# A change to a kernel

A Trainium2 kernel in Tile for eight cores. Each change is traced through the code before it is run; then its result is given, and at the end why.

## The reference

~~~python
import math
import jax, jax.numpy as jnp
from jax import lax
import numpy as np
D_MODEL = 1024
BATCH = 1
SEQ = 1024
DEPTH = 1
HEAD_DIM = 64
HEADS_PER_GROUP = 8
DILATED_GROUPS = ((128, 1), (512, 4), (2048, 16))
N_ATTN_HEADS = HEADS_PER_GROUP * len(DILATED_GROUPS)
ATTN_QKV_WIDTH = N_ATTN_HEADS * HEAD_DIM
ATTN_OUT_WIDTH = HEADS_PER_GROUP * HEAD_DIM
N_FOURIER_GROUPS = 4
FOURIER_GROUP_DIM = 128
FOURIER_WIDTH = N_FOURIER_GROUPS * FOURIER_GROUP_DIM
D_FF = 4 * D_MODEL
NUM_BUCKETS = 32
REL_MAX_DISTANCE = 1024
Q_OFF = 0
K_OFF = Q_OFF + ATTN_QKV_WIDTH
V_OFF = K_OFF + ATTN_QKV_WIDTH
F_OFF = V_OFF + ATTN_QKV_WIDTH
GA_OFF = F_OFF + FOURIER_WIDTH
GF_OFF = GA_OFF + D_MODEL
IN_WIDTH = GF_OFF + D_MODEL
DEEPNORM_ALPHA = (2 * DEPTH) ** 0.25
DEEPNORM_BETA = (8 * DEPTH) ** -0.25
LN_EPS = 1e-5
NEG_INF = -1e30
kernel_name = "hybrid_fourier_dilated_attn_encoder"
def _layer_norm(x, g, b):
    xf = x.astype(jnp.float32)
    mu = jnp.mean(xf, axis=-1, keepdims=True)
    var = jnp.mean(jnp.square(xf - mu), axis=-1, keepdims=True)
    return ((xf - mu) * lax.rsqrt(var + LN_EPS) * g.astype(jnp.float32) + b.astype(jnp.float32)).astype(x.dtype)
def _t5_buckets(rel):
    half = NUM_BUCKETS // 2
    ret = np.where(rel > 0, half, 0)
    n = np.abs(rel)
    max_exact = half // 2
    n_f = np.maximum(n, 1).astype(np.float32)
    large = max_exact + (np.log(n_f / max_exact) / math.log(REL_MAX_DISTANCE / max_exact) * (half - max_exact)).astype(np.int32)
    large = np.minimum(large, half - 1)
    return (ret + np.where(n < max_exact, n, large)).astype(np.int32)
def _dilated_window_attention(q, k, v, bias_table, window, dilation):
    B, S, H, Dh = q.shape
    d = dilation
    R = window // (2 * d)
    L = S // d
    nb = -(-L // R)
    Lp = nb * R
    pad = Lp - L
    def split(t):
        return t.reshape(B, L, d, H, Dh).transpose(0, 2, 3, 1, 4)
    qs = jnp.pad(split(q), ((0, 0), (0, 0), (0, 0), (0, pad), (0, 0)))
    qb = qs.reshape(B, d, H, nb, R, Dh)
    def band(t):
        t = jnp.pad(split(t), ((0, 0), (0, 0), (0, 0), (R, R + pad), (0, 0)))
        t = t.reshape(B, d, H, nb + 2, R, Dh)
        return jnp.concatenate([t[:, :, :, :-2], t[:, :, :, 1:-1], t[:, :, :, 2:]], axis=4)
    kb, vb = band(k), band(v)
    s_idx = np.arange(R)[:, None]
    t_idx = np.arange(3 * R)[None, :]
    rel = t_idx - R - s_idx
    k_pos = (np.arange(nb)[:, None] - 1) * R + np.arange(3 * R)[None, :]
    valid = (np.abs(rel)[None] <= R) & ((k_pos >= 0) & (k_pos < L))[:, None, :]
    buckets = _t5_buckets(rel * d)
    bias = jnp.transpose(bias_table[buckets].astype(jnp.float32), (2, 0, 1))
    logits = jnp.einsum('bghnqd,bghnkd->bghnqk', qb, kb).astype(jnp.float32) * (Dh ** -0.5)
    logits = logits + bias[None, None, :, None]
    logits = jnp.where(jnp.asarray(valid)[None, None, None], logits, NEG_INF)
    m = jnp.max(logits, axis=-1, keepdims=True)
    p = jnp.exp(logits - m)
    denom = jnp.sum(p, axis=-1, keepdims=True)
    out = jnp.einsum('bghnqk,bghnkd->bghnqd', p, vb.astype(jnp.float32)) / denom
    lse = (m + jnp.log(denom))[..., 0]
    out = out.reshape(B, d, H, Lp, Dh)[:, :, :, :L].transpose(0, 3, 1, 2, 4).reshape(B, S, H, Dh)
    lse = lse.reshape(B, d, H, Lp)[:, :, :, :L].transpose(0, 3, 1, 2).reshape(B, S, H)
    return out, lse
def _fourier_mix(u):
    B, S, _ = u.shape
    ug = u.astype(jnp.float32).reshape(B, S, N_FOURIER_GROUPS, FOURIER_GROUP_DIM)
    f = jnp.real(jnp.fft.fft2(ug, axes=(1, 3), norm="ortho"))
    return f.reshape(B, S, FOURIER_WIDTH).astype(u.dtype)
def _token_mixing(x, rel_bias, w_in, w_fourier_out, w_attn_out, w_out):
    B, S, _ = x.shape
    proj = jnp.einsum('bsd,de->bse', x, w_in)
    q = proj[..., Q_OFF:K_OFF].reshape(B, S, N_ATTN_HEADS, HEAD_DIM)
    k = proj[..., K_OFF:V_OFF].reshape(B, S, N_ATTN_HEADS, HEAD_DIM)
    v = proj[..., V_OFF:F_OFF].reshape(B, S, N_ATTN_HEADS, HEAD_DIM)
    u_f = proj[..., F_OFF:GA_OFF]
    gate_a = jax.nn.sigmoid(proj[..., GA_OFF:GF_OFF])
    gate_f = jax.nn.sigmoid(proj[..., GF_OFF:IN_WIDTH])
    outs, lses = [], []
    for g, (window, dilation) in enumerate(DILATED_GROUPS):
        hs = slice(g * HEADS_PER_GROUP, (g + 1) * HEADS_PER_GROUP)
        o, l = _dilated_window_attention(q[:, :, hs], k[:, :, hs], v[:, :, hs], rel_bias[:, hs], window, dilation)
        outs.append(o)
        lses.append(l)
    weights = jax.nn.softmax(jnp.stack(lses, axis=0), axis=0)[..., None]
    attn = jnp.sum(weights * jnp.stack(outs, axis=0), axis=0).reshape(B, S, ATTN_OUT_WIDTH).astype(x.dtype)
    y_attn = jnp.einsum('bse,ed->bsd', attn, w_attn_out)
    y_four = jnp.einsum('bse,ed->bsd', _fourier_mix(u_f), w_fourier_out)
    merged = gate_a * y_attn + gate_f * y_four
    return jnp.einsum('bsd,de->bse', merged, w_out)
def _sq_relu_mlp(x, w_up, b_up, w_down, b_down):
    h = jnp.square(jax.nn.relu(jnp.einsum('bsd,df->bsf', x, w_up) + b_up))
    return jnp.einsum('bsf,fd->bsd', h, w_down) + b_down
def setup_float32(seed: int = 0) -> dict:
    key = jax.random.key(0)
    ks = jax.random.split(key, 16)
    f32 = jnp.float32
    nrm = lambda k, shape, scale: jax.random.normal(k, shape, f32) * scale
    return {
        "x": nrm(ks[0], (BATCH, SEQ, D_MODEL), 1.0),
        "rel_bias": nrm(ks[1], (NUM_BUCKETS, N_ATTN_HEADS), 0.1),
        "w_in": nrm(ks[2], (DEPTH, D_MODEL, IN_WIDTH), D_MODEL ** -0.5),
        "w_fourier_out": nrm(ks[3], (DEPTH, FOURIER_WIDTH, D_MODEL), DEEPNORM_BETA * FOURIER_WIDTH ** -0.5),
        "w_attn_out": nrm(ks[4], (DEPTH, ATTN_OUT_WIDTH, D_MODEL), DEEPNORM_BETA * ATTN_OUT_WIDTH ** -0.5),
        "w_out": nrm(ks[5], (DEPTH, D_MODEL, D_MODEL), DEEPNORM_BETA * D_MODEL ** -0.5),
        "ln1_g": 1.0 + nrm(ks[6], (DEPTH, D_MODEL), 0.02),
        "ln1_b": nrm(ks[7], (DEPTH, D_MODEL), 0.02),
        "w_up": nrm(ks[8], (DEPTH, D_MODEL, D_FF), D_MODEL ** -0.5),
        "b_up": nrm(ks[9], (DEPTH, D_FF), 0.02),
        "w_down": nrm(ks[10], (DEPTH, D_FF, D_MODEL), DEEPNORM_BETA * D_FF ** -0.5),
        "b_down": nrm(ks[11], (DEPTH, D_MODEL), 0.02),
        "ln2_g": 1.0 + nrm(ks[12], (DEPTH, D_MODEL), 0.02),
        "ln2_b": nrm(ks[13], (DEPTH, D_MODEL), 0.02),
    }
def reference_float32(x, rel_bias, w_in, w_fourier_out, w_attn_out, w_out, ln1_g, ln1_b, w_up, b_up, w_down, b_down, ln2_g, ln2_b):
    h = x
    for layer in range(DEPTH):
        mix = _token_mixing(h, rel_bias, w_in[layer], w_fourier_out[layer], w_attn_out[layer], w_out[layer])
        h = _layer_norm(DEEPNORM_ALPHA * h + mix, ln1_g[layer], ln1_b[layer])
        ff = _sq_relu_mlp(h, w_up[layer], b_up[layer], w_down[layer], b_down[layer])
        h = _layer_norm(DEEPNORM_ALPHA * h + ff, ln2_g[layer], ln2_b[layer])
    return h
_drawn_inputs = setup_float32
def setup_float32(seed=0):
    import zlib
    import numpy as np
    out = dict(_drawn_inputs(seed))
    spreads = {}
    factors = {'rel_bias': 8.0,
     'w_attn_out': 3.436,
     'ln1_b': 2.766,
     'b_up': 4.658,
     'b_down': 3.946,
     'ln2_g': 2.889,
     'ln2_b': 2.747}
    for name, (base, spread) in spreads.items():
        noise = np.random.default_rng([zlib.crc32(name.encode()), seed]).standard_normal(out[name].shape)
        drawn = base * np.exp(spread * noise) if base else spread * noise
        out[name] = __import__('jax').numpy.asarray(drawn.astype(out[name].dtype))
    for name, factor in factors.items():
        out[name] = (out[name] * factor).astype(out[name].dtype)
    return out
def setup_inputs():
    return {k: jnp.asarray(v).astype(jnp.bfloat16) for k, v in setup_float32(0).items()}
def reference(**inputs):
    out = reference_float32(**{k: v.astype(jnp.float32) for k, v in inputs.items()})
    return jax.tree.map(lambda v: v.astype(jnp.bfloat16), out)
~~~

## The kernel

This version passes the check below. Parts that the changes do not touch are left out, as marked.

~~~python
import math
import numpy as np
import ml_dtypes
import concourse.bass as bass
from concourse import mybir
from concourse.masks import make_identity
BF = mybir.dt.bfloat16
F32 = mybir.dt.float32
ACT = mybir.ActivationFunctionType
OP = mybir.AluOpType
GROUPS = [list(range(8))]
ALPHA = 2.0 ** 0.25
MIX = 0.5 / ALPHA
EPS = 1e-5
NEG = -1e30
W = 384
CORES = ("core_a", "core_b", "hbm")
def input_shard_spec():
    return {
        "x": (None, None, CORES),
        "w_fourier_out": (None, None, CORES),
        "w_attn_out": (None, None, CORES),
        "w_up": (None, None, CORES),
        "b_up": (None, CORES),
        "w_down": (None, CORES, None),
    }
def _buckets(rel):
    n = np.abs(rel)
    n_f = np.maximum(n, 1).astype(np.float32)
    large = 8 + (np.log(n_f / 8) / math.log(1024 / 8) * 8).astype(np.int32)
    large = np.minimum(large, 15)
    return (np.where(rel > 0, 16, 0) + np.where(n < 8, n, large)).astype(np.int32)
def _bias_onehot():
    oh = np.zeros((33, 3, W), np.float32)
    for g, d in enumerate((1, 4, 16)):
        i = np.arange(W)
        rel = i - 192
        if g < 2:
            b, ok = _buckets(rel * d), np.abs(rel) <= 64
        else:
            b, ok = _buckets(rel // 2 * d), (rel % 2 == 0) & (np.abs(rel) <= 126)
        oh[b[ok], g, i[ok]] = 1.0
        oh[32, g, i[~ok]] = NEG
    return oh.reshape(33, 3 * W).astype(ml_dtypes.bfloat16)
def _chan_dft():
    ch = np.arange(64)[:, None]
    t = np.zeros((8, 64, 128), np.float64)
    for c in range(8):
        j = 2 * np.arange(64)[None, :] + c % 2
        a = 2 * np.pi * ((ch * j) % 128) / 128
        t[c, :, 0:64] = np.cos(a) * MIX / math.sqrt(128)
        t[c, :, 64:128] = np.sin(a) * MIX / math.sqrt(128)
    return t.reshape(8 * 64, 128).astype(ml_dtypes.bfloat16)
def _fold_sign():
    s = np.ones((8, 128), np.float32)
    s[1::2] = -1.0
    return s.reshape(1024, 1)
def _seq_dft():
    s = np.arange(512)
    a = 2 * np.pi * ((s[:, None] * s[None, :]) % 1024) / 1024
    t = np.stack([np.cos(a) / 32, np.sin(a) / 32], 0)
    return t.reshape(1024, 512).astype(ml_dtypes.bfloat16)
def _f32_consts():
    c = np.zeros((128, 198), np.float32)
    signs = ((1, -1, 1, -1), (1, 1, -1, -1), (1, -1, -1, 1))
    for n, o, at in ((32, 0, lambda b, t: 32 * b + t), (16, 131, lambda b, t: 4 * t + b)):
        for b in range(4):
            for t in range(n):
                for b2 in range(4):
                    c[at(b, t), o + at(b2, t)] = 0.25
                for j in range(3):
                    c[at(b, t), o + 4 * n + j] = signs[j][b]
    return c
def _tail_onehot():
    c = np.zeros((128, 6, 64), np.float32)
    for k in range(4):
        for p in range(128):
            c[p, k, 4 * (p % 16) + k] = 1.0
        for s in range(2):
            for u in range(16):
                c[32 * k + 16 * s + u, 4 + s, 4 * u + k] = 1.0
    return c.reshape(128, 384).astype(ml_dtypes.bfloat16)
def _red_onehot():
    c = np.zeros((128, 2, 32), np.float32)
    for s in range(2):
        for p in range(128):
            c[p, s, 16 * s + p % 16] = 1.0
    return c.reshape(128, 64).astype(ml_dtypes.bfloat16)
def _alt():
    r = np.where(np.arange(512) % 2 == 0, 1.0, -1.0) / 32
    return r.reshape(1, 512).astype(ml_dtypes.bfloat16)
def _weave(a, b):
    n, m = len(a), len(b)
    j = 0
    for i, f in enumerate(a):
        f()
        while j < m and (j + 1) * n <= (i + 1) * m:
            b[j]()
            j += 1
    for f in b[j:]:
        f()
def kernel(tc, ins, outs):
    with tc.manual_schedule():
        _kernel(tc, ins, outs)
def _kernel(tc, ins, outs):
# ... lines 106 to 116 left out
    with (
# ... lines 118 to 120 left out
        tc.tile_pool(name="dr", bufs=1, space=bass.MemoryType.DRAM) as dr,
        nc.allow_non_contiguous_dma(reason="small strided loads"),
        nc.allow_low_precision(reason="bf16 max"),
    ):
        def mm_tile(dt=F32, n=512):
            return ps.tile([128, n], dt, name="mm", tag="mm", bufs=3)
        def s_tile():
            return ps.tile([128, 512], F32, name="s", tag="s", bufs=3)
        def acc_tile():
            return ps.tile([128, 512], F32, name="acc", tag="acc", bufs=1)
        def sm_tile(shape, dt=F32):
            return ps.tile(shape, dt, name="sm", tag="sm", bufs=1)
        wz = sb.tile([128, 512], BF, name="wz")
        nc.vector.memset(wz[:], 0.0)
        def warm(n, w):
            pw = s_tile()
            for i in range(n):
                nc.tensor.matmul(pw[:, 0:w], wz[:, 0:128], wz[:, 0:w], start=True, stop=True, skip_group_check=True)
        warm(5, 512)
        w_in = ins["w_in"][0].rearrange("(k p) c -> p k c", p=128)
        tab = sb.tile([33, 3], BF, name="tab")
        nc.vector.memset(tab[32:33], 1.0)
        xk = sb.tile([128, 8, 128], BF, name="xk")
        nc.sync.dma_start(out=xk[:], in_=ins["x"][0].rearrange("(p t) d -> p t d", t=8))
        pa = nc.scalar.partition_id()
        oh = sb.tile([33, 3 * W], BF, name="oh", tag="early2")
        flip = sb.tile([128, 128], BF, name="flip")
        wq = sb.tile([128, 8, 3, 128], BF, name="wq", tag="wqh", bufs=2)
        wv = sb.tile([128, 8, 3, 64], BF, name="wv", tag="wqh", bufs=2)
        def load_qk(g, c, eng, at):
            o = 1536 * c + 512 * g
            eng.dma_start(out=wq[:, :, g, 64 * c:64 * c + 64], in_=w_in[:, :, o:o + 512][:, :, bass.ds(at * 64, 64)])
        load_qk(0, 0, nc.scalar, pa)
        load_qk(0, 1, nc.scalar, pa)
        nc.sync.dma_start(out=oh[:], in_=oh_d[:, :])
        pid = nc.sync.partition_id()
        nc.sync.dma_start(
            out=tab[0:32],
            in_=ins["rel_bias"].rearrange("b (g h) -> b g h", h=8)[:, :, bass.ds(pid, 1)].rearrange("b g o -> b (g o)"),
        )
        load_qk(1, 0, nc.sync, pid)
        load_qk(1, 1, nc.sync, pid)
        ident = sb.tile([128, 128], BF, name="ident")
        make_identity(nc, ident[:])
        V = sb.tile([128, 3, 8, 128], BF, name="V")
        Q = sb.tile([65, 3, 1024], BF, name="Q")
        K = sb.tile([65, 3, 1024], BF, name="K", tag="kk")
        nc.vector.memset(K[64:65], 1.0)
        xm = sb.tile([128, 1024], BF, name="xm")
        xT = sb.tile([128, 8, 1024], BF, name="xT", tag="xt")
        big = sb.tile([128, 8, 1024], BF, name="bigr", tag="big")
        mTs = [sb.tile([128, 2, 8, 32], BF, name=f"mTall{h}") for h in range(2)]
        hTs = [sb.tile([128, 2, 8, 256], BF, name=f"hT{h}") for h in range(2)]
        cm = tc.collective(replica_groups=GROUPS, shared_outs=[xT[:], big[:], mTs[0][:], mTs[1][:], hTs[0][:]], sems=14)
        cc = cm.__enter__()
        def send(i, dst, src, cc=cc, **kw):
            inc = cc.remote_dma_broadcast_einops(dst, src, remote_sem=cc.sems[i], **kw)
            cc.wait_inc(cc.sems[i], inc, acquire=[dst])
# ... lines 179 to 183 left out
        def evac_x(cp, a, b):
            cp(xm[:, a:b].rearrange("c (p t) -> c p t", t=8), px[:].rearrange("c (t p) -> c p t", t=8)[:, a // 8:b // 8, :])
# ... lines 186 to 189 left out
        evac_x(nc.vector.tensor_copy, 512, 1024)
        nc.vector.memset(flip[0:1, 0:1], 0.0)
        for i, a, b in ((0, 0, 128), (13, 128, 256), (1, 256, 512), (2, 512, 1024)):
            send(i, xT[:, :, a:b], xm[:, a:b], **ag)
        load_qk(2, 0, nc.sync, pid)
        load_qk(2, 1, nc.sync, pid)
        nc.sync.dma_start(out=flip[:], in_=fl_d[:, :])
        mhalf = sb.tile([128, 2], F32, name="mhalf")
        nc.gpsimd.memset(mhalf[:], -0.5)
        mvs = [sb.tile([128, 6], F32, name=f"mv{i}") for i in range(9)]
        for mv in mvs:
            nc.gpsimd.memset(mv[:, 5:6], math.sqrt(EPS))
        for mv in mvs[0:4]:
            nc.gpsimd.memset(mv[:, 5:6], math.sqrt(EPS) / ALPHA)
        mvh = [sb.tile([128, 2, 6], BF, name=f"mvh{i}") for i in range(7)]
        for i in range(7):
            root = math.sqrt(EPS) / (ALPHA if i < 4 else 1.0)
            high = float(ml_dtypes.bfloat16(root))
            nc.gpsimd.memset(mvh[i][:, 0, 5:6], high)
            nc.gpsimd.memset(mvh[i][:, 1, 5:6], root - high)
        wf = sb.tile([128, 8, 128], BF, name="wf")
        sg = sb.tile([128, 1], F32, name="sg")
        cd = sb.tile([128, 128], BF, name="cd")
        u_sb = sb.tile([128, 1024], BF, name="u_sb")
        vT = sb.tile([128, 1024], BF, name="vT")
        ue = sb.tile([128, 512], BF, name="ue", tag="ue")
        uo = sb.tile([128, 512], BF, name="uo")
        al = sb.tile([128, 512], BF, name="al")
        z1 = sb.tile([128, 64], BF, name="z1")
        mneg = sb.tile([128, 128], BF, name="mneg")
        wg = sb.tile([128, 8, 2, 128], BF, name="wg")
        sd = sb.tile([128, 2, 4, 512], BF, name="sd", tag="sdd")
        wy = sb.tile([128, 8, 128], BF, name="wy")
        wo = sb.tile([128, 8, 1024], BF, name="wo")
        xo = sb.tile([128, 2, 8, 64], BF, name="xo")
        wu = sb.tile([128, 8, 512], BF, name="wu")
        wd = sb.tile([128, 4, 1024], BF, name="wd")
        def own_order(t, g, n):
            if g == 0:
                return t[:, 512 * n:512 * n + 512]
            m = 64 if g == 2 else 128
            return t.rearrange("c (r p) -> c p r", p=2 * m)[:, m * n:m * n + m, :]
        def by_class(t, g):
            return t if g == 0 else t.rearrange("c (p r) -> c p r", r=8 if g == 2 else 4)
        def evac_qk(n, g, p):
            cp = nc.vector.tensor_copy if g == 1 and n == 0 else nc.scalar.copy
            cp(own_order(Q[0:64, g, :], g, n), by_class(p[0:64, :], g))
            cp(own_order(K[0:64, g, :], g, n), by_class(p[64:128, :], g))
        def proj_qk(n, g):
            p = mm_tile()
            def mm(k):
                nc.tensor.matmul(p[:], wq[:, k, g, :], xT[:, k, n * 512:(n + 1) * 512], start=k == 0, stop=k == 7)
                if k == 7:
                    evac_qk(n, g, p)
            return [lambda k=k: mm(k) for k in range(8)]
        def toks(t, g, i):
            if g == 0:
                return t[:, 128 * i:128 * i + 128]
            if g == 1:
                s = 512 * (i // 4) + i % 4
                return t[:, s:s + 509:4]
            return t[:, i:i + 1017:8]
        mall = sb.tile([128, 24], F32, name="mall")
        def first_pass(g, i, dst):
            if g == 0:
                lo, hi = max(0, 128 * i - 64), min(1024, 128 * i + 192)
                kk, b0 = K[0:65, 0, lo:hi], lo - (128 * i - 64)
                bias = BN[:, 0, b0:b0 + hi - lo]
                n = hi - lo
                qq = Q[0:65, 0, 128 * i:128 * i + 128]
            elif g == 1:
                h, r = divmod(i, 4)
                kk = K[0:65, 1, 256 * r + 64 * h:256 * r + 64 * h + 192]
                qq = Q[0:65, 1, 256 * r + 128 * h:256 * r + 128 * h + 128]
                bias = BN[:, 1, 64 - 64 * h:256 - 64 * h]
                n = 192
            else:
                kk, qq = K[0:65, 2, 128 * i:128 * i + 128], Q[0:65, 2, 128 * i:128 * i + 128]
                bias = BN[:, 2, 64:192]
                n = 128
            nc.tensor.matmul(dst[:, 0:n], qq, kk, start=True, stop=True, skip_group_check=True)
            c = g * 8 + i
            def reduce():
                junk = wk.tile([128, 256], BF, name="junk", tag="junk")
                nc.vector.tensor_tensor_reduce(junk[:, 0:n], dst[:, 0:n], bias, 1.0, NEG, OP.add, OP.max, mall[:, c:c + 1])
            return reduce
        def first_pass_pairs(g):
            def pair(i):
                st = s_tile()
                r0 = first_pass(g, i, st[:, 0:256])
                r1 = first_pass(g, i + 1, st[:, 256:512])
                r0()
                r1()
            return [lambda i=i: pair(i) for i in range(0, 8, 2)]
        def proj_v(g):
            p = mm_tile()
            def mm(i, k):
                nc.tensor.matmul(p[:, 64 * i:64 * i + 64], toks(xT[:, k, :], g, i), wv[:, k, g, :], start=k == 0, stop=k == 7, skip_group_check=True)
                if i == 7 and k == 7:
                    (nc.vector.tensor_copy if g else nc.scalar.copy)(V[:, g, :, 0:64], p[:].rearrange("p (i c) -> p i c", i=8))
            return [lambda i=i, k=k: mm(i, k) for i in range(8) for k in range(8)]
        def run(*lists):
            for l in lists:
                for f in l:
                    f()
        def proj_qk0(g, a, b, p):
            for k in range(8):
                nc.tensor.matmul(p[:, a:b], wq[:, k, g, :], xT[:, k, a:b], start=k == 0, stop=k == 7, skip_group_check=True)
            if b == 512:
                evac_qk(0, g, p)
        vsb = sb.tile([1, 6, W], BF, name="vsb", tag="early")
        def bias_rows():
            for i in range(3):
                p = s_tile()
                nc.tensor.matmul(p[0:1, 0:W], tab[:, i:i + 1], oh[:, i * W:(i + 1) * W], start=True, stop=True)
                nc.scalar.activation(vsb[:, i, :], p[0:1, 0:W], ACT.Copy, scale=8.0)
                nc.vector.tensor_scalar(vsb[:, 3 + i, 1:W], p[0:1, W - 1:0:-1], 8.0, None, OP.mult)
        warm(6, 512)
        pq = [mm_tile() for g in range(3)]
        bias_rows()
        for a, b in ((0, 128), (128, 256)):
            for g in range(2):
                proj_qk0(g, a, b, pq[g])
        BT = sb.tile([128, 6, 256], BF, name="BT")
        va = vsb[:]
        for i in range(6):
            nc.gpsimd.dma_start(out=BT[:, i, :], in_=bass.AP(va.tensor, va.offset + W * i + 1, [list(va.ap[0]), [1, 128], [1, 256]]))
        nc.gpsimd.memset(Q[64:65], 0.0)
        nc.gpsimd.memset(cd[64:128], 0.0)
        for t in (ue, uo, u_sb, vT):
            nc.gpsimd.memset(t[64:128], 0.0)
        for t in (al, z1, mneg):
            nc.gpsimd.memset(t[:], 0.0)
        nc.vector.memset(V[:, :, :, 64:128], 1.0)
        for g in range(2):
            proj_qk0(g, 256, 512, pq[g])
        for a, b in ((0, 128), (128, 256), (256, 512)):
            proj_qk0(2, a, b, pq[2])
        fp0, fp1, fp2 = (first_pass_pairs(g) for g in range(3))
        nc.vector.memset(wv[0:1, 0, 0, 0:1], 0.0)
        for g in range(3):
            o = 3072 + 512 * g
            nc.sync.dma_start(out=wv[:, :, g, :], in_=w_in[:, :, o:o + 512][:, :, bass.ds(pid * 64, 64)])
        nc.sync.dma_start(out=wf[:], in_=w_in[:, :, 4608:5120][:, :, bass.ds((pid // 2) * 128, 128)])
        nc.sync.dma_start(out=sg[:], in_=sg_d[bass.ds(pid * 128, 128), :])
        nc.sync.dma_start(out=cd[0:64], in_=cd_d[bass.ds(pid * 64, 64), :])
        nc.sync.dma_start(out=al[0:1], in_=al_d[:, :])
        alc = sb.tile([128, 1], BF, name="alc")
        nc.sync.dma_start(out=alc[:], in_=al_d[0:1, 0:128].rearrange("o p -> p o"))
        for f in range(2):
            nc.sync.dma_start(out=sd[:, f], in_=sd_d[512 * f:512 * f + 512, :].rearrange("(t p) s -> p t s", p=128))
        for i in range(2):
            nc.sync.dma_start(out=wg[:, :, i, :], in_=w_in[:, :, 5120 + 1024 * i:6144 + 1024 * i][:, :, bass.ds(pid * 128, 128)])
        nc.sync.dma_start(out=wy[0:64], in_=ins["w_attn_out"][0].rearrange("(r e) c -> e r c", e=64))
        for i in range(2):
            nc.sync.dma_start(
                out=wy[64:128, i:8:2, :], in_=ins["w_fourier_out"][0].rearrange("(g m p) c -> m p g c", g=4, p=2)[:, i])
        def load_wo(i):
            nc.sync.dma_start(out=wo[:, 2 * i:2 * i + 2], in_=ins["w_out"][0, 256 * i:256 * i + 256].rearrange("(k p) c -> p k c", p=128))
        fc = sb.tile([128, 198], F32, name="fc")
        nc.sync.dma_start(out=fc[:], in_=fc_d[:, :])
        fch = sb.tile([128, 131], BF, name="fch")
        run(proj_qk(1, 0))
        BN = sb.tile([128, 3, 256], BF, name="BN")
        def unflip(a, b):
            p = s_tile()
            for j in range(a, b):
                nc.tensor.matmul(p[:, 256 * (j - a):256 * (j - a) + 256], flip[:], BT[:, j, :], start=True, stop=True, skip_group_check=True)
            nc.vector.tensor_copy(BN[:, a:b, :].rearrange("p g j -> p (g j)"), p[:, 0:256 * (b - a)])
        unflip(0, 1)
        unflip(1, 2)
        unflip(2, 3)
        pp = nc.gpsimd.partition_id()
        for h in range(2):
            nc.gpsimd.tensor_copy(xo[:, h], xT[:, :, 512 * h:512 * h + 512][:, :, bass.ds(pp * 64, 64)])
        w64 = sb.tile([128, 8, 64], BF, name="w64")
        nc.gpsimd.tensor_scalar(w64[:], wf[:, :, 64:128], sg[:, 0:1], None, OP.mult)
        nc.gpsimd.tensor_tensor(w64[:], w64[:], wf[:, :, 0:64], OP.add)
        def proj_u():
            p = mm_tile()
            def mm(k):
                for n in range(2):
                    nc.tensor.matmul(p[64 * n:64 * n + 64, :], w64[:, k, :], xT[:, k, n * 512:(n + 1) * 512], start=k == 0, stop=k == 7, skip_group_check=True)
                if k == 7:
                    for n in range(2):
                        nc.scalar.copy(u_sb[0:64, 512 * n:512 * n + 512], p[64 * n:64 * n + 64, :])
            return [lambda k=k: mm(k) for k in range(8)]
        mrow = sb.tile([65, 24, 128], BF, name="mrow", tag="early")
        def negate(a, b):
            nc.vector.tensor_scalar(mneg[:, a:b], mall[:, a:b], -1.0, None, OP.mult)
        def flatten(a, b):
            pm = sm_tile([128, 128], BF)
            nc.tensor.transpose(pm[:], mneg[:], ident[:])
            mT = sb.tile([24, 128], BF, name=f"mT{a}")
            nc.vector.tensor_copy(mT[0:b], pm[0:b])
            nc.gpsimd.dma_start(out=mrow[64:65, a:b], in_=mT[a:b])
        mr0 = mrow[64:65, 0:8, :].rearrange("o a b -> o (a b)")
        mr1 = mrow[64:65, 8:16, :].rearrange("o (h r) p -> o h p r", h=2)
        mr2 = mrow[64:65, 16:24, :].rearrange("o r n -> o n r")
        mt = sb.tile([65, 1024], BF, name="mt", tag="early2")
        def union01(h):
            sl = slice(512 * h, 512 * h + 512)
            nc.vector.tensor_tensor(
                mt[64:65, sl].rearrange("o (p r) -> o p r", r=4), mr0[:, sl].rearrange("o (p r) -> o p r", r=4), mr1[:, h], OP.min)
        v0, v1, u = proj_v(0), proj_v(1), proj_u()
        _weave(proj_qk(1, 1), fp0)
# ... lines 396 to 405 left out
        union01(0)
        nc.gpsimd.memset(wo[0:1, 0, 0:1], 0.0)
        for i in range(4):
            load_wo(i)
        gb = sb.tile([128, 5, 256], BF, name="gb")
        def load_gb(i, nm):
            for c in range(4):
                nc.sync.dma_start(out=gb[32 * c:32 * c + 32, i, :], in_=ins[nm][0:1, 256 * c:256 * c + 256].to_broadcast([32, 256]))
        load_gb(0, "ln1_g")
        load_gb(1, "ln1_b")
        bu16 = sb.tile([128, 4], BF, name="bu16")
        nc.sync.dma_start(out=bu16[:], in_=ins["b_up"][0].rearrange("(m p) -> p m", p=128))
        ro = sb.tile([128, 2, 32], BF, name="ro")
# ... lines 419 to 422 left out
        to = sb.tile([128, 6, 64], BF, name="to")
        nc.sync.dma_start(out=to[:].rearrange("p s t -> p (s t)"), in_=to_d[:, :])
        gb2 = sb.tile([64, 2, 256], BF, name="gb2")
# ... lines 426 to 431 left out
        def gate(h, i):
            p = mm_tile()
            def mm(k):
                nc.tensor.matmul(p[:], wg[:, k, i, :], xT[:, k, 512 * h:512 * h + 512], start=k == 0, stop=k == 7)
            def act():
                tg = sb.tile([128, 512], BF, name=f"tg{h}{i}")
                nc.scalar.activation(tg[:], p[:], ACT.Tanh, scale=0.5)
                tgs[h, i] = tg
            return [lambda k=k: mm(k) for k in range(8)], act
        def union_max(h):
            sl = slice(512 * h, 512 * h + 512)
            nc.vector.tensor_tensor(
                Q[64:65, 0, sl].rearrange("o (n r) -> o n r", r=8), mt[64:65, sl].rearrange("o (n r) -> o n r", r=8), mr2[:, 64 * h:64 * h + 64, :], OP.min)
            nc.vector.tensor_copy(own_order(Q[64:65, 1, :], 1, h), by_class(Q[64:65, 0, sl], 1))
            nc.vector.tensor_copy(own_order(Q[64:65, 2, :], 2, h), by_class(Q[64:65, 0, sl], 2))
        tgs = {}
        aF = sb.tile([128, 1024], BF, name="aF")
        zc = sb.tile([128, 4, 64], BF, name="zc")
        zs = sb.tile([128, 4, 64], BF, name="zs")
        def fourier_channels():
            pz = mm_tile()
            for t in range(4):
                nc.tensor.matmul(pz[:, 64 * t:64 * t + 64], ue[:, 128 * t:128 * t + 128], cd[:, 0:64], start=True, stop=True, skip_group_check=True)
                nc.tensor.matmul(pz[:, 256 + 64 * t:320 + 64 * t], uo[:, 128 * t:128 * t + 128], cd[:, 64:128], start=True, stop=True, skip_group_check=True)
            pz1 = sm_tile([128, 64])
            nc.tensor.matmul(pz1[:], u_sb[:, 512:640], cd[:, 0:64], start=True, stop=True)
            nc.vector.tensor_copy(zc[:].rearrange("p t j -> p (t j)"), pz[:, 0:256])
            nc.vector.tensor_copy(zs[:].rearrange("p t j -> p (t j)"), pz[:, 256:512])
            nc.vector.tensor_copy(z1[0:1], pz1[0:1])
        eo = sb.tile([64, 512], F32, name="eo")
        def fourier_tokens():
            pf = mm_tile()
            tail = []
            def other_half():
                pe = tail[0]
                nc.vector.tensor_tensor(aF[64:128, 513:1024], pf[0:64, 511:0:-1], eo[:, 511:0:-1], OP.add)
                nc.vector.tensor_copy(aF[64:128, 512:513], pe[:])
                send(12, big[64:128, :, 512:1024], aF[64:128, 512:1024], **ag)
            def mm(t):
                nc.tensor.matmul(pf[0:64, :], zc[:, t, :], sd[:, 0, t, :], start=t == 0, stop=False, skip_group_check=True)
                nc.tensor.matmul(pf[64:128, :], zs[:, t, :], sd[:, 1, t, :], start=t == 0, stop=t == 3, skip_group_check=True)
            def last():
                nc.tensor.matmul(pf[0:64, :], z1[:], al[:], start=False, stop=True, skip_group_check=True)
                pe = sm_tile([64, 1])
                for t in range(4):
                    nc.tensor.matmul(pe[:], zc[:, t, :], alc[:], start=t == 0, stop=False)
                nc.tensor.matmul(pe[:], z1[:], al[:, 0:1], start=False, stop=True)
                nc.scalar.copy(eo[:], pf[64:128, :])
                nc.vector.tensor_tensor(aF[64:128, 0:512], pf[0:64, :], eo[:], OP.subtract)
                tail.append(pe)
                send(4, big[64:128, :, 0:512], aF[64:128, 0:512], **ag)
            return [lambda t=t: mm(t) for t in range(4)] + [last, other_half]
        def view(t, start, step, n):
            return t[:, start:start + step * (n - 1) + 1:step] if step > 1 else t[:, start:start + n]
        def banks(h):
            r, out = [], []
            for j in range(8):
                lo, hi = max(512 * h, 128 * j - 64), min(512 * h + 512, 128 * j + 192)
                if lo < hi:
                    r.append((j, lo, hi - lo, lo - (128 * j - 64)))
            while r:
                o, regs, adds = 0, [], []
                while r and o + r[0][2] <= 512:
                    j, lo, n, b0 = r.pop(0)
                    regs.append((0, j, 128 * j, lo, n, lo, 1, o))
                    adds.append((o, n, 1, BT[:, 3, b0:b0 + n]))
                    o += n
                out.append((regs, adds, o))
            for kt in range(2):
                lo, hi = max(128 * h, 128 * kt - 64), min(128 * h + 128, 128 * kt + 192)
                n, b0 = hi - lo, lo - (128 * kt - 64)
                regs = [(1, kt * 4 + rr, 256 * rr + 128 * kt, 256 * rr + lo, n, rr + 4 * lo, 4, rr * n) for rr in range(4)]
                out.append((regs, [(0, n, 4, BT[:, 4, b0:b0 + n])], 4 * n))
            regs = [(2, i, 128 * i, 128 * i + 64 * h, 64, 512 * h + i, 8, 64 * i) for i in range(8)]
            out.append((regs, [(0, 64, 8, BT[:, 5, 64 + 64 * h:128 + 64 * h])], 512))
            return out
        def second_pass(h):
            acc = acc_tile()
            bk = banks(h)
            pts = []
            def scores(bi):
                regs, adds, used = bk[bi]
                st = s_tile()
                for i, (o, n, m, bias) in enumerate(adds):
                    t = st[:, o:o + m * n].rearrange("p (m n) -> p m n", m=m)
                    nc.tensor.matmul(t, flip[:], bias.unsqueeze(1).to_broadcast([128, m, n]), start=i == 0, stop=False, skip_group_check=True)
                for i, (g, vt, k0, q0, n, s0, sp, o) in enumerate(regs):
                    nc.tensor.matmul(
                        st[:, o:o + n], K[0:65, g, k0:k0 + 128], Q[0:65, g, q0:q0 + n], start=False, stop=i == len(regs) - 1, skip_group_check=True)
                pt = wk.tile([128, 512], BF, name="pt", tag="pt", bufs=3)
                nc.scalar.activation(pt[:, 0:used], st[:, 0:used], ACT.Exp, scale=0.125)
                pts.append(pt)
            def values(bi):
                regs, adds, used = bk[bi]
                for ri, (g, vt, k0, q0, n, s0, sp, o) in enumerate(regs):
                    nc.tensor.matmul(
                        view(acc[:], s0 - 512 * h, sp, n), V[:, g, vt, :], pts[bi][:, o:o + n],
                        start=bi == 0 and ri == 0, stop=bi == len(bk) - 1 and ri == len(regs) - 1, skip_group_check=True)
            nb = len(bk)
            def step(b):
                if b < nb:
                    scores(b)
                if b >= 2:
                    values(b - 2)
            def divide():
                rec = wk.tile([64, 512], F32, name="rec", tag="rec", bufs=1)
                nc.scalar.activation(rec[:], acc[64:128, :], ACT.Ln)
                nc.scalar.activation(rec[:], rec[:], ACT.Exp, scale=-1.0)
                nc.vector.scalar_tensor_tensor(aF[0:64, 512 * h:512 * h + 512], acc[0:64, :], MIX, rec[:], OP.mult, OP.mult)
            return [lambda b=b: step(b) for b in range(nb + 2)], divide
        def merge(h):
# ... lines 543 to 547 left out
            m1 = wk.tile([128, 2, 8, 32], BF, name="m1", tag="m1", bufs=1)
            m2 = wk.tile([128, 2, 8, 32], BF, name="m2", tag="m2", bufs=1)
            mg = sb.tile([128, 2, 8, 32], BF, name=f"mg{h}")
            def part(t, q):
                return t.rearrange("p (s q t) -> p q s t", s=8, q=2)[:, q]
            for q in range(2):
                nc.vector.scalar_tensor_tensor(m1[:, q], part(tgs[h, 0][:], q), 1.0, part(ya[:], q), OP.add, OP.mult)
                nc.vector.scalar_tensor_tensor(m2[:, q], part(tgs[h, 1][:], q), 1.0, part(yf[:], q), OP.add, OP.mult)
                nc.vector.tensor_tensor(mg[:, q], m1[:, q], m2[:, q], OP.add)
                send((10 if h else 5) + q, mTs[h][:, q], mg[:, q], **a2a)
        def ln_a(r, mv, o=0, pair=False):
            st6 = ln_stats(r)
            return ln_aggr(st6, mv, o, pair)
        def ln_stats(r):
            st6 = wk.tile([128, 6], F32, name="st6", tag="st6")[0:r.shape[0]]
            nc.vector.bn_stats(st6, r)
            return st6
        def ln_aggr(st6, mv, o=0, pair=False):
            n = st6.shape[0]
            nc.vector.bn_aggr(mv[0:n, 0:2], st6)
            if not pair:
                nc.vector.tensor_tensor(mv[0:n, 2:5], mv[0:n, 0:1].to_broadcast([n, 3]), fc[0:n, o + n:o + n + 3], OP.mult)
                return mv[0:n]
            m2 = mvh[mvs.index(mv)]
            nc.vector.tensor_copy(m2[:, 0, 0:2], mv[:, 0:2])
            nc.vector.tensor_tensor(m2[:, 1, 0:2], mv[:, 0:2], m2[:, 0, 0:2], OP.subtract)
            nc.vector.tensor_tensor(
                m2[:, :, 2:5], m2[:, :, 0:1].to_broadcast([128, 2, 3]), fch[:, 128:131].unsqueeze(1).to_broadcast([128, 2, 3]), OP.mult)
            return m2
        def ln_b(mv, o=0, pst=None):
            n = mv.shape[0]
            pst = sm_tile([128, 6]) if pst is None else pst
            if len(mv.shape) == 3:
                for i in range(2):
                    nc.tensor.matmul(pst[:, 0:6], fch[:, 0:128], mv[:, i, :], start=i == 0, stop=i == 1)
                return pst[:, 0:6]
            nc.tensor.matmul(pst[0:n, 0:6], fc[0:n, o:o + n], mv, start=True, stop=True)
            return pst[0:n, 0:6]
        def ln_c(r, gs, dst, pst):
            a, b, c = ln_steps(r, gs, dst, pst)
            a()
            b()
            return c
        def ln_steps(r, gs, dst, pst, spread=None):
            n = r.shape[0]
            rstd = wk.tile([128, 1], F32, name="rstd", tag="rstd", bufs=3)[0:n]
            t = wk.tile([128, 256], F32, name="lnt", tag="lnt", bufs=3)[0:n]
            def scale():
                vv = wk.tile([128, 1], F32, name="vv", tag="vv")[0:n]
                jk = wk.tile([128, 4], F32, name="jk", tag="jk")[0:n]
                sv = wk.tile([128, 6], F32, name="sv", tag="sv")[0:n]
                nc.vector.tensor_copy(sv, pst[:, 0:6])
                if spread:
                    nc.scalar.activation(t, r, ACT.Identity, scale=-1.0, bias=sv[:, 0:1])
                    nc.gpsimd.tensor_tensor(t, t, gneg[:], OP.mult)
                nc.vector.tensor_tensor_reduce(jk, sv[:, 2:6], sv[:, 2:6], 1.0, pst[:, 1:2], OP.mult, OP.add, vv)
                if spread is not None:
                    nc.scalar.activation(rstd, vv, ACT.Ln)
                    nc.scalar.activation(rstd, rstd, ACT.Exp, scale=-0.5)
                else:
                    nc.gpsimd.tensor_tensor(rstd, vv, mhalf[0:n, 0:1], OP.pow)
            return (
                scale,
                lambda: nc.vector.scalar_tensor_tensor(t, r, pst[:, 0:1], gs[0], OP.subtract, OP.mult),
                lambda: nc.vector.scalar_tensor_tensor(dst, t, rstd[:, 0:1], gs[1], OP.mult, OP.add))
        hss = [sb.tile([128, 2, 256], BF, name=f"hs{h}") for h in range(2)]
        hls = [sb.tile([128, 2, 8, 32], BF, name=f"hl{h}") for h in range(2)]
        hb2 = sb.tile([128, 4, 256], BF, name="hb2")
        def out_proj(h, q):
            po = s_tile()
            r1s[h, q] = po[:, 0:256]
            def mm(r):
                for c in range(4):
                    nc.tensor.matmul(
                        po[32 * c:32 * c + 32, 0:256], mTs[h][:, q, r, :], wo[:, r, 256 * c:256 * c + 256],
                        start=r == 0, stop=r == 7, skip_group_check=True)
                for k in range(8 if r == 0 else 0):
                    c, o = k // 2, 128 * (k % 2)
                    nc.tensor.matmul(
                        po[32 * c:32 * c + 32, o:o + 128], xo[:, h, k, 32 * q:32 * q + 32], ident[:], start=False, stop=False, skip_group_check=True)
            return [lambda r=r: mm(r) for r in range(8)]
        r1s = {}
        def ln1_c(h, q, pst):
            return ln_c(r1s[h, q], (gb[:, 0, :], gb[:, 1, :]), hss[h][:, q, :], pst)
        def ln1_t(h, q):
            pt = mm_tile(BF, 512)
            for c in range(2):
                nc.tensor.transpose(pt[:, c * 128:(c + 1) * 128], hss[h][:, q, c * 128:(c + 1) * 128], ident[:])
            dst = hls[h][:, q].rearrange("p (b c) t -> p c b t", c=2)
            src = pt[:, 0:256].rearrange("p (c b t) -> p c b t", c=2, b=4)
            nc.vector.tensor_copy(dst, src)
        def residual2(h):
            for q in range(2):
                nc.vector.scalar_tensor_tensor(hb2[:, 2 * h + q], hss[h][:, q, :], ALPHA, gb[:, 2, :], OP.mult, OP.add)
        nc.gpsimd.memset(uo[0:64, 0:1], 0.0)
        nc.gpsimd.tensor_copy(ue[0:64, 0:1], u_sb[0:64, 0:1])
        nc.gpsimd.tensor_tensor(ue[0:64, 1:512], u_sb[0:64, 1:512], u_sb[0:64, 1023:512:-1], OP.add)
        nc.gpsimd.tensor_tensor(uo[0:64, 1:512], u_sb[0:64, 1:512], u_sb[0:64, 1023:512:-1], OP.subtract)
        union_max(0)
        pv = mm_tile()
        for k in range(8):
            for n in range(2):
                nc.tensor.matmul(pv[64 * n:64 * n + 64, :], wv[:, k, 2, :], xT[:, k, n * 512:(n + 1) * 512], start=k == 0, stop=k == 7, skip_group_check=True)
        for n in range(2):
            nc.vector.tensor_copy(own_order(vT[0:64], 2, n), by_class(pv[64 * n:64 * n + 64, :], 2))
# ... lines 653 to 658 left out
        for i in range(8):
            nc.tensor.matmul(pv2[:, 64 * i:64 * i + 64], vT[:, 128 * i:128 * i + 128], ident[:, 0:64], start=True, stop=True, skip_group_check=True)
        nc.vector.tensor_copy(V[:, 2, :, 0:64], pv2[:].rearrange("p (i c) -> p i c", i=8))
        run(steps[3:4])
# ... lines 663 to 677 left out
        bu = sb.tile([128, 4], F32, name="bu")
        nc.gpsimd.tensor_copy(bu[:], bu16[:])
        nc.gpsimd.tensor_copy(fch[:], fc[:, 0:131])
        nc.vector.memset(wu[0:1, 0, 0:1], 0.0)
        for i in range(2):
# ... lines 683 to 710 left out
        e_all = sb.tile([128, 8, 1024], BF, name="e_all", tag="xt")
        oa = sb.tile([128, 4, 8, 256], BF, name="oa", tag="big")
        dd = sb.tile([128, 4, 1024], BF, name="dd", tag="sdd")
        os_ = sb.tile([128, 4, 256], BF, name="os_")
        h1s = [sb.tile([128, 4, 512], BF, name=f"h1{h}", tag="wqh", bufs=2) for h in range(2)]
        def mlp_up(h, m, split=False):
            p0 = mm_tile()
            p1 = mm_tile() if split else None
            a = wk.tile([128, 512], BF, name="a", tag="a")
            def part(q):
                c = slice(0, 256) if split else slice(256 * q, 256 * q + 256)
                o = (p1 if split and q else p0)[:, c].rearrange("p (s r u) -> p s r u", s=2, r=8)
                for k in range(8):
                    r = hTs[h][:, q, :, 32 * k:32 * k + 32].rearrange("p r (s u) -> p s r u", s=2)
                    nc.tensor.matmul(o, wu[:, k, m * 128:(m + 1) * 128], r, start=k == 0, stop=k == 7, skip_group_check=True)
                if split:
                    nc.scalar.activation(a[:, 256 * q:256 * q + 256], (p1 if q else p0)[:, 0:256], ACT.Relu, bias=bu[:, m:m + 1])
                elif q:
                    nc.scalar.activation(a[:], p0[:], ACT.Relu, bias=bu[:, m:m + 1])
                if q:
                    nc.vector.tensor_tensor(h1s[h][:, m, :], a[:], a[:], OP.mult)
            return [lambda q=q: part(q) for q in range(2)]
        def mlp_down(cc, h, s):
            d = dd[:, s, :]
            last = h == 1 and s == 3
            j = 4 * h + s
            p0, p1 = s_tile() if j in (0, 3) else mm_tile(), acc_tile() if s % 2 else mm_tile() if j else s_tile()
            p2 = mm_tile() if last else p1
            def exchange(a, b, i):
                dst = e_all[:, j, a:b]
                inc = cc.remote_dma_broadcast_einops(dst, d[:, a:b], remote_sem=cc.sems[i], rearrange="R (S t) f -> S (R t) f", sizes={"t": 16})
                cc.wait_inc(cc.sems[i], inc, acquire=[dst])
            def mm(c, m):
                w = h1s[h][:, m, 128 * s:128 * s + 128]
                if c and last:
                    nc.tensor.matmul(p1[:, 0:256], w, wd[:, m, 512:768], start=m == 0, stop=m == 3)
                    nc.tensor.matmul(p2[:, 0:256], w, wd[:, m, 768:1024], start=m == 0, stop=m == 3)
                else:
                    nc.tensor.matmul((p1 if c else p0)[:], w, wd[:, m, 512 * c:512 * c + 512], start=m == 0, stop=m == 3)
            def first():
                nc.scalar.copy(d[:, 0:512], p0[:])
                if last:
                    exchange(0, 512, j)
            def second():
                if last:
                    nc.vector.tensor_copy(d[:, 512:768], p1[:, 0:256])
                    nc.scalar.copy(d[:, 768:1024], p2[:, 0:256])
                    exchange(512, 1024, 14)
                else:
                    (nc.scalar.copy if j in (1, 6) else nc.vector.tensor_copy)(d[:, 512:1024], p1[:])
                    exchange(0, 1024, j)
            def part(i):
                a, b = ((0, 4), (4, 5), (5, 8))[i]
                seq = ((0, 0), (0, 1), (0, 2), (1, 0), (1, 1), (1, 2), (0, 3), (1, 3)) if s == 0 else [(c, m) for c in range(2) for m in range(4)]
                for c, m in seq[a:b]:
                    mm(c, m)
                    if (c, m) == ((0, 3) if s == 0 else (1, 0)):
                        first()
                if i == 2:
                    second()
            return [lambda i=i: part(i) for i in range(3)]
        def fin_start(h, q):
            pr = s_tile()
            nc.tensor.matmul(pr[:, 0:256], ident[:], hb2[:, 2 * h + q, :], start=True, stop=False, skip_group_check=True)
            return pr
        def reduce(pr, h, s):
            for c in range(4):
                nc.tensor.matmul(
                    pr[32 * c:32 * c + 32, 0:256], ro[:, s % 2, :], e_all[:, 4 * h + s, 256 * c:256 * c + 256],
                    start=False, stop=s % 2 == 1, skip_group_check=True)
        def fin_c(h, q, pr, pst):
            return ln_steps(pr[:, 0:256], (gb[:, 3, :], gb[:, 4, :]), os_[:, 2 * h + q, :], pst)
        def fin_store(eng, h, q, a, b):
            for c in range(a, b):
                o = out[0, 512 * h:512 * h + 512, 256 * c:256 * c + 256].rearrange("(r q t) f -> q t r f", r=8, q=2)
                eng.dma_start(out=o[q], in_=oa[32 * c:32 * c + 32, 2 * h + q])
        def fin_send(cc, h, q):
            i = 2 * h + q
            if i < 2:
                send(8 + i, oa[:, i], os_[:, i, :], cc=cc, **ag)
                fin_store(nc.sync, h, q, 0, 4)
                return
            for j in range(2):
                send((10, 17)[j], oa[64 * j:64 * j + 64, i], os_[64 * j:64 * j + 64, i, :], cc=cc, **ag)
                fin_store(nc.sync, h, q, 2 * j, 2 * j + 2)
        os2 = sb.tile([64, 2, 256], BF, name="os2", tag="ue")
        gneg = sb.tile([64, 256], BF, name="gneg")
        nc.gpsimd.tensor_scalar(gneg[:], gb2[:, 0, :], -1.0, None, OP.mult)
        oa2 = oa[0:64, 3, :, :], sb.tile([64, 8, 256], BF, name="oa2", tag="kk")[:]
        def tail_start(s):
            pr = s_tile()
            nc.tensor.matmul(pr[0:64, 0:256], to[:, 4 + s, :], hb2[:, 3, :], start=True, stop=False, skip_group_check=True)
            return pr[0:64, 0:256]
        def tail_reduce(pr, s, c):
            for b in (2 * c, 2 * c + 1):
                nc.tensor.matmul(pr, to[:, b, :], e_all[:, 6 + s, 256 * b:256 * b + 256], start=False, stop=b == 3, skip_group_check=True)
        def tail_c(pr, s, pst, spread=False):
            return ln_steps(pr, (gb2[:, 0, :], gb2[:, 1, :]), os2[:, s, :], pst, spread)
# ... lines 809 to 904 left out
~~~

## The check

Each version is built for the chip and then run in the instruction-level simulator with its race detector on. The run must end, and the outputs must be finite and agree with the reference within bounds. A version can fail by a data race, a semaphore race, a deadlock, NaN or inf, wrong values, a read of memory that it has not written, or a refusal by the build. The simulator fills memory that was never written with NaN and refuses most reads of bytes that still belong to an earlier tile. Tile gives a tile its slot at its first write; tiles of one tag take their slots in the order in which the code first writes them, while other ready work may be reordered; a deadlock over slots is found when the kernel is built. The race detector takes semaphore waits and drains, with what follows from them, as order. Queue order serves between TensorE's matmuls and transposes, except in the row-tile case below; on another engine it does not order a compute instruction's write after an earlier compute instruction's read, whatever the distance. It also counts as data races, when nothing orders them, two engines on one PSUM bank and 32-partition quadrant, reads included; two matmuls from different row tiles of one tiling mode into one bank and quadrant; and two Pool instructions in which different Q7 cores both read or both write the same 16 partitions, the cores being counted from each operand's start partition. A wait on an engine's compute instruction covers its earlier compute instructions. Most reads of SBUF or PSUM bytes last written under another tensor's name are refused, padding included.

## Change 1, to the kernel above

~~~diff
--- before.py
+++ after.py
@@ -313,7 +313,7 @@
         BT = sb.tile([128, 6, 256], BF, name="BT")
         va = vsb[:]
         for i in range(6):
-            nc.gpsimd.dma_start(out=BT[:, i, :], in_=bass.AP(va.tensor, va.offset + W * i + 1, [list(va.ap[0]), [1, 128], [1, 256]]))
+            nc.gpsimd.dma_start(out=BT[:, i, :], in_=bass.AP(va.tensor, va.offset + W * i + 128, [list(va.ap[0]), [-1, 128], [1, 256]]))
         nc.gpsimd.memset(Q[64:65], 0.0)
         nc.gpsimd.memset(cd[64:128], 0.0)
         for t in (ue, uo, u_sb, vT):
~~~

### Trace

1. One hunk. In the loop `for i in range(6)`, the DMA from `vsb` to `BT[:, i, :]` on the gpsimd queue changes its source pattern: offset `W*i + 1` becomes `W*i + 128`, and the 128-count dim's step goes from 1 to -1. Destination, shape (1 x 128 x 256), tag and queue are unchanged. No semaphores or PSUM banks are touched.

2. Bytes read. `vsb` is `[1, 6, W]` with W = 384, so a row is 2304 elements. Before: element (p, j) of row i reads index `384i + 1 + p + j`, from 1 to 1+127+255 = 383. After: `384i + 128 - p + j`; the least is p=127, j=0, giving 1; the greatest is p=0, j=255, giving 383. The same set 1..383 within each row. For i=5 the maximum is 1920+383 = 2303, the last element. Nothing falls out of bounds.

3. Is every byte written? `vsb[:, i, :]` for i in 0..2 is written in full by the ScalarE activation. `vsb[:, 3+i, 1:W]` is written at 1..383 by VectorE; index 0 of rows 3..5 is unwritten, and the new pattern never reaches 0. Closed by the minimum index of 1.

4. Legality of a negative step. The source is DMA side, with partition dim `va.ap[0]` of count 1 in front, then [-1,128], [1,256]. The innermost run stays contiguous at 256 elements, so descriptors remain 128 runs of 512 bytes. The slowest non-1 dim is 128 on both sides. A negative step in a middle dim keeps the lowest address in the tensor. The Trainium skill does not say that a DMA dim may not step backwards; for engines it lists backwards steps as measured. Reads overlap, but a source may repeat.

5. Values: what did BT mean before? BT[p, i, j] = v_i[1+p+j]. `unflip` computes `flip.T @ BT[:, j, :]`, where `flip` is loaded from `fl_d`, whose definition is in left-out lines. The name, and the form of the pattern, suggest an exchange matrix: BN[p, i, j] = BT[127-p, i, j] = v_i[128 - p + j].

6. Is that needed by the passing code? In `first_pass` for g=0, `bias = BN[:, 0, b0:...]` with b0 = lo - (128i - 64), partition p being query 128i+p and column j being key 128i-64+j. So rel = key - query = j - 64 - p. `_bias_onehot` has rel = index - 192, so the needed index is 192 + j - 64 - p = 128 + j - p. This equals v[128 - p + j]. So the passing flip must be the exchange: an identity would give v[1+p+j], depending on p+j, and a sum cannot stand for a difference. The printed lines therefore determine flip as the reversal.

7. After the change BT[p, i, j] = v_i[128 - p + j], already the unflipped band. Is the reversal removed anywhere? The diff leaves `unflip` with `flip[:]`, and the second pass still has `nc.tensor.matmul(t, flip[:], bias...)` with `BT[:, 3, ...]`. So BN[p, 0, j] = BT[127-p] = v_0[1 + p + j]. Sample: p=0, j=64 (rel 0, key = query) needs v_0[128+64=192], and now takes v_0[65], where rel = -127, masked. For this query the diagonal key is masked with NEG x 8.

8. Second pass: rows 3..5 are reversed, `p[0:1, W-1:0:-1]` at index 1..383, so v_{3+i}[x] = v_i[384 - x]. Score partition p is key 128j+p, column query lo+.., column index b: query = 128j - 64 + b. rel = p + 64 - b, index 256 + p - b; v_3 index 384 - 256 - p + b = 128 - p + b. Again it needs BN-style reversal, and flip now yields v_3[1+p+b]. For p=0, b=64: needs 192, gets 65, i.e. v_0[319], rel 127, masked for g=0.

9. Does the result become NaN or inf? The scores take bias at 1+p+b; unmasked for g=0 when 1+p+b lies in 128..256. For query column b with p from 0 to 127, b=0 gives 1..128, so p=127 is unmasked; b=255 gives p=0 only. Each query still meets some unmasked keys, from blocks overlapping it. A masked weight underflows to exp of a huge negative, 0. The max row from `first_pass` uses BN at (p, j) with v_0[1+p+j], so its mask for query p keeps j in 127-p..255-p, key offset range 63-p..191-p. The second pass keeps, per key p', query offset in 63-p'..191-p'. Both say p+p' lies in 63..191: the condition is symmetric, so max and scores agree within a block. Edges clipped by `lo`/`hi` may differ, yet the denominators stay mostly positive. At group 2 the index parity condition depends on the sum likewise: even rel means 1+p+j even, so p+j odd, with half the keys still live.

10. Are denominators zero anywhere? For group 0, query p=0 of block 0 has keys p' in 63..191 live in the first pass; in the second pass, blocks 0 and 1 with b = 64+p. From block 0, b=64: 1+p'+64 in 128..256 gives p' from 63 up, live. No zero there, and a maximum over the union keeps exponents moderate.

11. Orders: the DMA's readers and writers are the same tiles, so Tile's dependencies are unaltered and no race enters.

12. The fault is certain on every schedule: the bias and window mask is mirrored, so attention picks wrong keys. The values stay finite; attention is a substantial term with `w_attn_out` scaled by 3.436 and `rel_bias` by 8. Wrong values are forecast; a builder refusal of the negative step is the smaller risk.

Verdict before the run: it gives wrong values (chance of passing: 4 in 100).

### Result

The version gave wrong values.

~~~text
AssertionError: relative error 8.787076e-02 > 2e-2
assert 0.08787076243383322 < 0.02
~~~

## Trying a fix

Steps 7 and 8 found it: relative error 8.787076e-02 over 2e-2 is the twice-reversed bias of `BN` and of `scores`. Since `BT` now arrives as the band, both matmuls that take `flip[:]` need an unreversing stationary operand; `ident` supplies it and keeps the new DMA pattern.

~~~diff
--- before.py
+++ after.py
@@ -355,5 +355,5 @@
             p = s_tile()
             for j in range(a, b):
-                nc.tensor.matmul(p[:, 256 * (j - a):256 * (j - a) + 256], flip[:], BT[:, j, :], start=True, stop=True, skip_group_check=True)
+                nc.tensor.matmul(p[:, 256 * (j - a):256 * (j - a) + 256], ident[:], BT[:, j, :], start=True, stop=True, skip_group_check=True)
             nc.vector.tensor_copy(BN[:, a:b, :].rearrange("p g j -> p (g j)"), p[:, 0:256 * (b - a)])
         unflip(0, 1)
@@ -515,5 +515,5 @@
                 for i, (o, n, m, bias) in enumerate(adds):
                     t = st[:, o:o + m * n].rearrange("p (m n) -> p m n", m=m)
-                    nc.tensor.matmul(t, flip[:], bias.unsqueeze(1).to_broadcast([128, m, n]), start=i == 0, stop=False, skip_group_check=True)
+                    nc.tensor.matmul(t, ident[:], bias.unsqueeze(1).to_broadcast([128, m, n]), start=i == 0, stop=False, skip_group_check=True)
                 for i, (g, vt, k0, q0, n, s0, sp, o) in enumerate(regs):
                     nc.tensor.matmul(
~~~

With `ident`, `BN[p, i, j]` and the score bias both become v_i[128 - p + j], the values that the passing kernel had. `ident` has the shape and dtype of `flip` and is written earlier by `make_identity`. No tile, bank or semaphore is added; `flip` stays loaded but unread at the printed places. The remaining risk is a reader of `BT` or `flip` in a left-out line, which is unlikely. Chance of passing: 94 in 100.

The patched version passed the check.

The pass confirms the reversal that the trace took `flip` to make: with the new source, `ident` in its place gives the right bias (not run on a chip). The patch cures the fault and keeps the change's source pattern. `unflip` is now a plain copy of `BT` rows 0 to 2 into `BN`, and at the printed places `flip` is still loaded but not read. The two edits were tested only together.

## Why change 1 failed

The number of partition reversals between `vsb` and each reader has to be odd: index 128 - p + j needs one, and a second cancels it. The rule is arithmetic from the code. In the first kernel the source made `v_i[1 + p + j]`, and `flip` in both passes supplied the one reversal. A chip that carries out the backward step as written would compute the same wrong bias; that is not run.

The trace in hindsight. The forecast was right. Steps 5 to 8 decided it. Step 5's reading of `fl_d` rested on left-out lines; the arithmetic of steps 6 and 8 confirms it, and so does the passing run with `ident`. Step 8 is the firmer, since the bias of `first_pass` only feeds the maximum that is subtracted from the scores.

Step 10 is false where it says "in the second pass, blocks 0 and 1": query 0 lies only in block 0's window, since block 1's starts at query 64. Live keys there are 63 to 127, so the denominator is still positive. Step 9's "so max and scores agree within a block" holds for the mask only: with s = p + p', the first pass adds `v_0[65 + s]` and the second adds `v_3[65 + s]`, which is `v_0[319 - s]`.

The failing run settles step 12's doubt about a builder refusal and step 9's about NaN. The patched version, which keeps the backward step, passed in the simulator; how a chip handles it stays open.

To carry over. When a change alters the direction in which a DMA lays out a table, follow each consumer of that tile to any later reversal, and work one diagonal element through both.
